# A change to a kernel

A Trainium2 kernel in Tile. Each change is traced through the code before it is run; then its result is given, and at the end why.

## The inputs

From the reference program:

~~~python
D_MODEL = 2048
BATCH = 1
SEQ = 256
DEPTH = 1
N_MIXERS = 4
MEM_LEN = 256
RMS_EPS = 1e-6
NEG = -1e30
BIG = 1e30
SSD_EXPAND = 2
SSD_D_INNER = SSD_EXPAND * D_MODEL
SSD_HEAD_DIM = 64
SSD_N_HEADS = SSD_D_INNER // SSD_HEAD_DIM
SSD_N_GROUPS = 8
SSD_HPG = SSD_N_HEADS // SSD_N_GROUPS
SSD_D_STATE = 128
SSD_CONV = 4
SSD_CHUNK = 128
SSD_CONV_DIM = SSD_D_INNER + 2 * SSD_N_GROUPS * SSD_D_STATE
SSD_IN_DIM = SSD_D_INNER + SSD_CONV_DIM + SSD_N_HEADS
NSA_HEAD_DIM = 128
NSA_N_HEADS = D_MODEL // NSA_HEAD_DIM
NSA_KV_GROUPS = 4
NSA_HPG = NSA_N_HEADS // NSA_KV_GROUPS
NSA_KV_DIM = NSA_KV_GROUPS * NSA_HEAD_DIM
NSA_CMP_BLOCK = 32
NSA_CMP_STRIDE = 16
NSA_CMP_HIDDEN = 256
NSA_SLC_BLOCK = 64
NSA_TOPK = 16
NSA_N_LOCAL = 2
NSA_WINDOW = 512
NSA_Q_BLOCK = 64
NSA_WIN_Q_BLOCK = 128
NSA_IN_DIM = NSA_N_HEADS * NSA_HEAD_DIM + 6 * NSA_KV_DIM + 3 * NSA_N_HEADS
SGU_CHUNK = 128
SGU_WIDTH = 2 * D_MODEL
SGU_GROUPS = 8
SGU_GROUP_DIM = SGU_WIDTH // SGU_GROUPS
XA_HEADS = 4
~~~

The reference program's inputs, by name, type and shape:

~~~text
x: float32 [1, 256, 2048]
mem: float32 [1, 256, 2048]
norm_pre: float32 [1, 3, 2048]
norm_post: float32 [1, 3, 2048]
norm_mem: float32 [1, 2048]
ssd_w_in: float32 [1, 2048, 10304]
ssd_conv_w: float32 [1, 4, 6144]
ssd_conv_b: float32 [1, 6144]
ssd_dt_bias: float32 [1, 64]
ssd_a_log: float32 [1, 64]
ssd_d: float32 [1, 64]
ssd_norm_g: float32 [1, 4096]
ssd_w_out: float32 [1, 4096, 2048]
nsa_w_in: float32 [0, 2048, 5168]
nsa_cmp_pos: float32 [0, 2, 32, 128]
nsa_cmp_w1: float32 [0, 2, 4096, 256]
nsa_cmp_w2: float32 [0, 2, 256, 128]
nsa_w_out: float32 [0, 2048, 2048]
sgu_w_in: float32 [0, 2048, 8192]
sgu_b_in: float32 [0, 8192]
sgu_ln_g: float32 [0, 4096]
sgu_w_spatial: float32 [0, 8, 128, 128]
sgu_b_spatial: float32 [0, 8, 128]
sgu_w_out: float32 [0, 4096, 2048]
pool_w_in: float32 [0, 2048, 2048]
pool_w_group: float32 [0, 4, 512, 512]
pool_scale: float32 [0, 4, 512]
pool_w_out: float32 [0, 2048, 2048]
xa_w_q: float32 [1, 2048, 512]
xa_w_kv: float32 [1, 2048, 1024]
xa_w_o: float32 [1, 512, 2048]
ffn_w_up: float32 [1, 2048, 11264]
ffn_conv_w: float32 [1, 3, 11264]
ffn_conv_b: float32 [1, 11264]
ffn_w_down: float32 [1, 5632, 2048]
~~~

## The kernel

This version passes the check below. Parts that the changes do not touch are left out, as marked.

~~~python
from contextlib import ExitStack
import concourse.bass as bass
import concourse.tile as tile
from concourse import mybir
from concourse._compat import with_exitstack
F32 = mybir.dt.float32
FR = mybir.dt.float32r
I32 = mybir.dt.int32
AF = mybir.ActivationFunctionType
OP = mybir.AluOpType
T = 256
DM = 2048
KD = DM // 128
DI = 4096
NH = 64
# ... lines 16 to 22 left out
GS = 16
# ... lines 24 to 33 left out
        self.lanes, self.pe, self.early, self.late, self.tail, self.opener = [], {}, [], [], [], None
@with_exitstack
def hybrid_layer_kernel(ctx, tc, xT, memT, pvd, alog, w_dt, w_in, w_kv, w_q, w_out, w_o, w_up, w_dn, out):
    nc = tc.nc
    V, S, P, PE = nc.vector, nc.scalar, nc.gpsimd, nc.tensor
    consts = ctx.enter_context(tc.tile_pool(name="consts", bufs=1))
    rawp = ctx.enter_context(tc.tile_pool(name="raw", bufs=RAW_BUFS))
    splitp = ctx.enter_context(tc.tile_pool(name="split", bufs=SPLIT_BUFS))
    psum = ctx.enter_context(tc.tile_pool(name="psum", bufs=1, space=bass.MemoryType.PSUM))
# ... lines 43 to 45 left out
    H = consts.tile([128, KD, 2 * T], FR, name="H")
    G = consts.tile([128, GS, 2 * T], FR, name="G")
# ... lines 48 to 50 left out
    tri = consts.tile([128, 128], F32, name="tri")
    after = consts.tile([128, 128], F32, name="after")
# ... lines 53 to 56 left out
    def col(name, j):
        return pv[:, PV[name] + j:PV[name] + j + 1]
    chunks, hi_t, lo_t, raw_t = [], {}, {}, {}
    state = {"dma": 0, "hi": 0, "lo": 0, "limit": 0}
    def issue_dma(c):
        src, n = chunks[c][:2]
        raw_t[c] = rawp.tile([128, 2048], F32, name="raw")
# ... lines 64 to 70 left out
    def split_hi(c, h):
        kind = chunks[c][2]
        if kind == "dt":
            if h == 0:
                hi = splitp.tile([128, 1024], FR, name="hi")
                lo = splitp.tile([128, 1024], FR, name="lo")
# ... lines 77 to 82 left out
        hi_t[c, h] = splitp.tile([128, 1024], FR, name="hi")
        S.activation(hi_t[c, h][:, :b - a], raw_t[c][:, a:b], AF.Copy)
    def split_lo(c, h):
        kind = chunks[c][2]
# ... lines 87 to 94 left out
        lo_t[c, h] = splitp.tile([128, 1024], FR, name="lo")
# ... lines 96 to 116 left out
    bg = []
    def step(n=1):
        while bg and n:
            if next(bg[0], bg) is bg:
                bg.pop(0)
            else:
                n -= 1
# ... lines 124 to 131 left out
    slots = []
    def new_chunk(src, n, kind="w"):
        chunks.append((src, n, kind))
        return len(chunks) - 1
    def slot():
        slots.append(Slot())
        return len(slots) - 1
# ... lines 139 to 141 left out
    def add_block(src, n, mov, post, lane_of=None):
# ... lines 143 to 147 left out
        PE.matmul(ps, whi, xhi, start=start, stop=False)
        PE.matmul(ps, whi, xlo, start=False, stop=False)
        PE.matmul(ps, wlo, xhi, start=False, stop=stop)
    def hilo(dst, src, scale=None):
        hi, lo = dst
        if scale is None:
            S.activation(hi, src, AF.Copy)
            yield
            V.tensor_tensor(lo, src, hi.bitcast(F32), op=OP.subtract)
        else:
            S.activation(hi, src, AF.Copy, scale=scale)
            yield
            V.scalar_tensor_tensor(lo, src, scale, hi.bitcast(F32), op0=OP.mult, op1=OP.subtract)
    def now(g):
        for _ in g:
            pass
    def halves(t):
        return t[:, 0:T], t[:, T:2 * T]
    class Norm:
        def __init__(self, pool, dim, prior=None, keep=None, name="rb"):
            self.pool, self.dim, self.prior, self.keep, self.name, self.n = pool, dim, prior, keep, name, 0
        def add(self, sq, eng=None, last=False):
            if self.n == 0:
                self.accs = [sq]
            elif last:
                self.accs.append(sq)
# ... lines 174 to 179 stand in the diff
            for t in range(2):
                PE.matmul(self.pss[t][:, 0:1], sq[:, t * 128:(t + 1) * 128], ones, start=(self.n == 0), stop=last)
            self.n += 1
        def pe1(self):
            ps = psum.tile([128, 512], F32, name="ms", bufs=2)
            self.pss = [ps, ps[:, 1:]]
            for t in range(2):
                for i, a in enumerate(self.accs):
                    PE.matmul(ps[:, t:t + 1], a[:, t * 128:(t + 1) * 128], ones, start=(i == 0),
                              stop=(i == len(self.accs) - 1))
            self.root()
        def root(self):
            v = self.pool.tile([128, 2], F32, name="nv", bufs=2)
            r = self.keep if self.keep is not None else self.pool.tile([128, 2], F32, name="nr", bufs=2)
            for t in range(2):
                V.tensor_scalar(v[:, t:t + 1], self.pss[t][:, 0:1], 1.0 / self.dim, EPS if self.prior is None else None,
                                op0=OP.mult, **({"op1": OP.add} if self.prior is None else {}))
            if self.prior is not None:
                q = self.prior
                V.tensor_tensor(v, v, q, op=OP.mult)
                V.tensor_tensor(v, v, q, op=OP.mult)
                V.tensor_scalar(v, v, EPS, None, op0=OP.add)
            P.tensor_tensor(r, v, mhalf, op=OP.pow)
            if self.prior is not None:
                P.tensor_tensor(r, r, self.prior, op=OP.mult)
            self.r = r
        def pe2(self, copy=True):
            ps = psum.tile([128, 512], F32, name="ms", bufs=2)
            for t in range(2):
                PE.transpose(ps[:, t * 128:(t + 1) * 128], self.r[:, t:t + 1].to_broadcast([128, 128]), ident)
            self.wide = ps[:, :T]
            if copy:
                self.rbc = self.pool.tile([128, T], F32, name=self.name, bufs=1 if self.name != "rb" else 2)
                V.tensor_copy(self.rbc, ps[:, :T])
    nc.scalar.dma_start(pv, pvd)
    P.iota(jp, pattern=[[1, 128]], base=0, channel_multiplier=-1)
    V.memset(ones, 1.0)
    V.memset(mhalf, -0.5)
    def make_consts():
        V.tensor_scalar(ident, jp, 0.0, None, op0=OP.is_equal)
        V.tensor_scalar(tri, jp, 0.0, None, op0=OP.is_ge)
        V.tensor_scalar(after, jp, 0.0, None, op0=OP.is_lt)
        V.tensor_tensor(fold, ident[:, 0:64], ident[:, 64:128], op=OP.add)
    phA = ExitStack()
    wA = phA.enter_context(tc.tile_pool(name="wA", bufs=1))
    B = {}
    movG = [G[:, k] for k in range(GS)]
    movH = [H[:, k] for k in range(KD)]
# ... lines 228 to 272 stand in the diff
        for t in range(2):
            PE.matmul(ps[:, t * NH:(t + 1) * NH], B["dtT"][:, t * 128:(t + 1) * 128], fold, start=True, stop=True)
        n = 2 * NH
        w = wA.tile([128, 768], F32, name="D", bufs=2)
        x, a, e, z, z2, p = (w[:, i * n:(i + 1) * n] for i in range(6))
        S.activation(x, ps[:, :n], AF.Copy)
        S.activation(nega, nega, AF.Exp)
        yield
        V.scalar_tensor_tensor(a, x, -1.0, x, op0=OP.mult, op1=OP.min)
        S.activation(e, a, AF.Exp)
        yield
        V.tensor_scalar(a, e, 2.0, None, op0=OP.add)
        V.reciprocal(p, a)
        yield
        V.tensor_tensor(z, e, p, op=OP.mult)
        V.tensor_tensor(z2, z, z, op=OP.mult)
        yield
        V.tensor_scalar(p, z2, 2.0 / 15, None, op0=OP.mult)
        for i in (13, 11, 9, 7, 5, 3):
            V.scalar_tensor_tensor(p, p, 2.0 / i, z2, op0=OP.add, op1=OP.mult)
        V.scalar_tensor_tensor(p, p, 2.0, z, op0=OP.add, op1=OP.mult)
        yield
        dt = dtt.rearrange("p a b -> p (a b)")
        V.scalar_tensor_tensor(dt, x, 0.0, p, op0=OP.max, op1=OP.add)
        B["a"] = a
        for t in range(2):
            V.scalar_tensor_tensor(a[:, t * NH:(t + 1) * NH], dtt[:, t], -1.0, nega, op0=OP.mult, op1=OP.mult)
    def dt3():
        a = B["a"]
        ps = psum.tile([128, 512], F32, name="ms", bufs=2)
        for t in range(2):
# ... lines 304 to 310 stand in the diff
            PE.transpose(ps[0:64, t * 128:(t + 1) * 128], acs[:, t], ident)
        r = wA.tile([64, T], F32, name="rowt", bufs=1)
        S.activation(r, ps[0:64, :T], AF.Copy)
        nc.sync.dma_start(rows_d, r)
    ssd_norm = Norm(wA, DI, keep=ry)
    def conv(ps, blk, dst):
        u = wA.tile([128, T], F32, name="u", bufs=3)
        w = PV["cw"] + 4 * blk
        S.activation(u, ps[:, :T], AF.Identity, bias=col("cb", blk), scale=pv[:, w + 3:w + 4])
        yield
        for j in (2, 1, 0):
            d = 3 - j
            V.scalar_tensor_tensor(u[:, d:], ps[:, :T - d], pv[:, w + j:w + j + 1], u[:, d:],
                                   op0=OP.mult, op1=OP.add)
        S.activation(dst, u, AF.Silu)
    def bc_post(which, blk):
        def post(ps):
            t = wA.tile([128, T], F32, name="xsT", bufs=2)
            yield from conv(ps, blk, t)
            yield
            d = wA.tile([128, 2 * T], FR, name=which, bufs=1)
            yield from hilo(halves(d), t)
            B[which] = d
        return post
    def cb_mm(g):
        def fn():
            ps = psum.tile([128, 512], F32, name="ms", bufs=2)
            b, c = B["BT"], B["CT"]
# ... lines 339 to 348 stand in the diff
        def fn():
            r = wA.tile([128, 2, T], F32, name="rows", bufs=3)
            src = rows_d[2 * i:2 * i + 2]
            nc.sync.dma_start(r, bass.AP(tensor=src.tensor, offset=src.offset, ap=[[0, 128], [T, 2], [1, T]]))
            B["rows", i] = r
        return fn
    def decay(i):
        def fn():
            r = B.pop(("rows", i))
            d = wA.tile([128, 768], F32, name="D", bufs=2)
# ... lines 359 to 376 stand in the diff
            B["M", i] = (mh, ml)
        return fn
    def xs_post(i):
        def post(ps):
            t = wA.tile([128, T], F32, name="xsT", bufs=2)
            yield from conv(ps, i, t)
            B["xsT", i] = t
        return post
    def xs_tr(i):
        def fn():
            t = B["xsT", i]
            ps = psum.tile([128, 512], F32, name="pt", bufs=1)
            for j in range(2):
                PE.transpose(ps[:, j * 128:(j + 1) * 128], t[:, j * 128:(j + 1) * 128], ident)
            B["pt", i] = ps
        return fn
    def xdt(i):
        def fn():
            ps = B.pop(("pt", i))
            f = wA.tile([128, T], F32, name="xd", bufs=1)
            V.tensor_tensor(f.rearrange("p (a h c) -> p a h c", a=2, h=2),
                            ps[:, :T].rearrange("p (a h c) -> p a h c", a=2, h=2),
                            dtt[:, :, 2 * i:2 * i + 2, None].to_broadcast([128, 2, 2, 64]), op=OP.mult)
            d = wA.tile([128, 2 * T], FR, name="xdr", bufs=1)
            yield from hilo(halves(d), f)
            B["xd", i] = d
        return fn
    def y_mm(i):
        def fn():
            mh, ml = B.pop(("M", i))
            d = B.pop(("xd", i))
            ps = psum.tile([128, 512], F32, name="py", bufs=1)
            mm3(ps[:, :], d[:, 0:128], d[:, 256:384], mh[:, 0:512], ml[:, 0:512], True, False)
            mm3(ps[:, 256:512], d[:, 128:256], d[:, 384:512], mh[:, 512:768], ml[:, 512:768], False, True)
            B["y", i] = ps
        return fn
    def z_post(i):
        def post(ps):
            t = wA.tile([128, T], F32, name="sz", bufs=2)
            S.activation(t, ps[:, :T], AF.Silu)
            B["sz", i] = t
        return post
    def y_post(i):
        def fn():
            y = B.pop(("y", i)).rearrange("p (a h l) -> p a h l", a=2, h=2)
            x = B.pop(("xsT", i)).rearrange("p (a l) -> p a l", a=2)
            sz = B.pop(("sz", i))
            t = wA.tile([128, T], F32, name="yt", bufs=1)
            t3 = t.rearrange("p (a l) -> p a l", a=2)
            for h in range(2):
                q = slice(64 * h, 64 * h + 64)
                V.scalar_tensor_tensor(t3[q], x[q], pv[q, PV["dsk"] + i:PV["dsk"] + i + 1], y[q, :, h],
                                       op0=OP.mult, op1=OP.add)
# ... lines 430 to 437 stand in the diff
        if kind == "pe":
            x.pe.setdefault(k, []).append(fn)
        else:
            getattr(x, kind).append(fn)
    order = []
    for g in range(NG):
        order += [("C", g), ("B", g)]
        if g == 0:
            order.append(("dt", 0))
        if g == NG // 2:
            order += [("wo", j) for j in range(KD)]
        for i in range(4 * g, 4 * g + 4):
            order += [("x", i), ("z", i)]
    order += [("wo2", j) for j in range(KD)]
    def wout_post(half, j):
        def post(ps):
            if half == 0:
                S.activation(m[:, j], ps[:, :T], AF.Copy)
# ... lines 456 to 503 stand in the diff
                r = s + 2 if i == 0 else s - 1
                hook(r, "early", load_rows(i))
                hook(r, "early", load_rows(i + 1))
                hook(s + 1 + d, "early", decay(i))
                hook(s + 1 + d, "early", decay(i + 1))
            if i < 2:
                hook(s + 2, "pe", xs_tr(i), 4 if i == 0 else 12)
                hook(s + 2, "late", xdt(i))
                hook(s + 3 if i == 0 else s + 2, "late", mk_m(i))
                hook(s + 4 if i == 0 else s + 3, "pe", y_mm(i), 6 if i == 0 else 10)
                hook(s + 4 if i == 0 else s + 3, "late", y_post(i))
            elif i < NP - 1:
                hook(s + 2, "early", mk_m(i))
                hook(s + 2, "pe", xs_tr(i), 4)
                hook(s + 2, "late", xdt(i))
                hook(s + 3, "pe", y_mm(i), 6)
                hook(s + 3, "late", y_post(i))
            else:
                hook(s + 1, "pe", xs_tr(i), 14)
                hook(s + 1, "late", mk_m(i))
                hook(s + 1, "late", xdt(i))
# ... lines 525 to 536 stand in the diff
        wB = B["wB"] = ctx.enter_context(tc.tile_pool(name="wB", bufs=1))
        B["x"] = wB.tile([128, KD, T], F32, name="x", bufs=1)
        B["n1"] = Norm(wB, DM, prior=ry)
        B["nm"] = Norm(wB, DM, name="rmem")
        B["K"] = B["o"] = wB.tile([128, XH, 2 * T], FR, name="KT", bufs=1)
        B["V"] = wB.tile([128, XH, 2, 2, 128], FR, name="Vt", bufs=1)
        for j in range(4):
            load_t(B["x"], memT, j)
# ... lines 545 to 571 stand in the diff
            wB = B["wB"]
            t = wB.tile([128, T], F32, name="ev", bufs=2)
            V.tensor_tensor(t, ps[:, :T], B["nm"].rbc, op=OP.mult)
            B["vT", h] = t
        return post
    def k_post(h):
        def post(ps):
            t = B["wB"].tile([128, T], F32, name="ev", bufs=2)
            V.tensor_tensor(t, ps[:, :T], B["nm"].rbc, op=OP.mult)
            yield from hilo(halves(B["K"][:, h]), t)
        return post
    def v_tr(h):
        def fn():
            t = B.pop(("vT", h))
            ps = psum.tile([128, 512], F32, name="pt", bufs=1)
            for j in range(2):
                PE.transpose(ps[:, j * 128:(j + 1) * 128], t[:, j * 128:(j + 1) * 128], ident)
            p3 = ps[:, :T].rearrange("p (a b) -> p a b", b=128)
            yield from hilo((B["V"][:, h, 0], B["V"][:, h, 1]), p3)
        return fn
    def q_post(h):
        def post(ps):
# ... lines 594 to 600 stand in the diff
    SC = 128 ** -0.5
    def s_mm(h):
        def fn():
            q = B.pop(("q", h))
            ps = psum.tile([128, 512], F32, name="py", bufs=1)
            for t in range(2):
                mm3(ps[:, t * T:(t + 1) * T], q[:, t * 128:(t + 1) * 128], q[:, T + t * 128:T + (t + 1) * 128],
                    B["K"][:, h, 0:T], B["K"][:, h, T:], True, True)
            B["s", h] = ps
        return fn
    def smax(h):
        def fn():
            wB = B["wB"]
            s3 = B.pop(("s", h)).rearrange("p (t k) -> p t k", t=2)
            mx = wB.tile([128, 2], F32, name="mx", bufs=2)
            sm = wB.tile([128, 2], F32, name="sm", bufs=2)
            yield
            V.tensor_reduce(mx, s3, axis=mybir.AxisListType.X, op=OP.max)
            V.tensor_scalar(mx, mx, -SC, None, op0=OP.mult)
            p = wB.tile([128, 2, T], F32, name="p", bufs=1)
            for t in range(2):
                S.activation(p[:, t], s3[:, t], AF.Exp, bias=mx[:, t:t + 1], scale=SC, accum_out=sm[:, t:t + 1])
            yield
            V.reciprocal(sm, sm)
            for t in range(2):
                V.tensor_scalar(p[:, t], p[:, t], sm[:, t:t + 1], None, op0=OP.mult)
            B["p", h] = p
        return fn
    def p_tr(h):
        def fn():
            p = B.pop(("p", h))
            wB = B["wB"]
            ps = psum.tile([128, 512], F32, name="ms", bufs=2)
            for mt in range(2):
                for t in range(2):
                    PE.transpose(ps[:, mt * T + t * 128:mt * T + (t + 1) * 128], p[:, t, mt * 128:(mt + 1) * 128],
                                 ident)
            pt = wB.tile([128, 2, 2 * T], FR, name="pT", bufs=1)
            yield from hilo((pt[:, 0], pt[:, 1]), ps)
            B["pT", h] = pt
        return fn
    def o_mm(h):
        def fn():
            pt = B.pop(("pT", h))
            v = B["V"]
            ps = psum.tile([128, 512], F32, name="pt", bufs=1)
            for mt in range(2):
                mm3(ps[:, :T], v[:, h, 0, mt], v[:, h, 1, mt], pt[:, 0, mt * T:(mt + 1) * T],
                    pt[:, 1, mt * T:(mt + 1) * T], mt == 0, mt == 1)
            B["op", h] = ps
        return fn
    def o_post(h):
        def fn():
            yield from hilo(halves(B["o"][:, h]), B.pop(("op", h))[:, :T])
        return fn
    at = {}
    for kind, h in (("k", 0), ("k", 1), ("k", 2), ("k", 3), ("v", 0), ("v", 1), ("q", 0), ("q", 1), ("q", 2), ("v", 2),
                    ("q", 3), ("v", 3)):
        if kind == "k":
            at[kind, h] = add_block(w_kv[h], 2048, movH, k_post(h))
        elif kind == "v":
            at[kind, h] = add_block(w_kv[XH + h], 2048, movH, v_post(h))
        else:
            at[kind, h] = add_block(w_q[h], 2048, movG, q_post(h))
    s_k0, s_q0, s_wo = at["k", 0], at["q", 0], at["v", 3] + 1
    hook(s_k0, "pe", lambda: B["nm"].pe1(), 2)
    hook(s_k0, "pe", lambda: B["n1"].pe1(), 6)
    hook(s_k0, "pe", lambda: B["nm"].pe2(), 7)
# ... lines 669 to 677 stand in the diff
    hook(s_q0, "early", lambda: step(10 ** 6))
    hook(s_q0, "pe", lambda: B["n2"].pe1(), 12)
    hook(s_q0, "pe", lambda: B["n2"].pe2(), 16)
    for h in range(XH):
        s = at["q", h]
        hook(s + 1, "pe", s_mm(h), 6)
        hook(s + 1, "late", smax(h))
# ... lines 685 to 688 left out
        else:
            hook(s + 1, "tail", p_tr(h))
    for h in range(XH):
        hook(at["v", h] + 1, "pe", v_tr(h), 2)
    hook(s_wo, "pe", o_mm(XH - 1), 6)
    hook(s_wo, "pe", o_post(XH - 1), 7)
# ... lines 695 to 705 stand in the diff
        def __getitem__(self, k):
            return B["o"][:, k]
        def __len__(self):
            return XH
    for j in range(KD):
        if j % 4 == 0:
            c = new_chunk(w_o[j // 4], 2048)
        s = s_wo if 0 < j < 4 else slot()
        slots[s].lanes.append((c, 4 * (j % 4), MovO(), wo_post(j), None))
    def fconv(ps, blk, dst_name, silu):
        wB = B["wB"]
        t = wB.tile([128, T], F32, name="ev", bufs=2)
        V.tensor_tensor(t, ps[:, :T], B["n4"].rbc, op=OP.mult)
        u = wB.tile([128, T], F32, name="fu", bufs=2)
        w = PV["fw"] + 3 * blk
        S.activation(u, t, AF.Identity, bias=col("fb", blk), scale=pv[:, w + 2:w + 3])
        yield
        for j in (1, 0):
            d = 2 - j
            V.scalar_tensor_tensor(u[:, d:], t[:, :T - d], pv[:, w + j:w + j + 1], u[:, d:],
                                   op0=OP.mult, op1=OP.add)
        if silu:
            s = wB.tile([128, T], F32, name="sg", bufs=2)
            S.activation(s, u, AF.Silu)
            return s
        return u
    def gate_post(f):
        def post(ps):
            B["gate", f] = yield from fconv(ps, f, "sg", True)
        return post
    def val_post(f):
        def post(ps):
            u = yield from fconv(ps, NF + f, "uv", False)
            V.tensor_tensor(u, u, B.pop(("gate", f)), op=OP.mult)
            yield from hilo(halves(G[:, f % GS]), u)
        return post
    def dn_post(si, j):
        def post(ps):
            wB = B["wB"]
            if si == 0:
                S.activation(m[:, j], ps[:, :T], AF.Copy)
                return
            V.tensor_tensor(m[:, j], ps[:, :T], m[:, j], op=OP.add)
# ... lines 749 to 757 stand in the diff
    first_up = len(slots)
    def add_up(f):
        nonlocal up_no
        if f == 0:
            s = add_block(w_up[up_no], 2048, movH, gate_post(f))
            add_block(w_up[up_no + 1], 2048, movH, val_post(f), lane_of=s)
        else:
            add_block(w_up[up_no], 2048, movH, gate_post(f))
            add_block(w_up[up_no + 1], 2048, movH, val_post(f))
# ... lines 767 to 769 left out
    for si, (f0, f1) in enumerate(SETS):
        while done < min(f1 + 1, NF):
            add_up(done)
            done += 1
        for j in range(KD):
            add_block(w_dn[si][j], (f1 - f0) * 128, [G[:, f % GS] for f in range(f0, f1)], dn_post(si, j))
    def chain3():
# ... lines 777 to 790 stand in the diff
        raw_t[c] = rawp.tile([128, 2048], F32, name="raw")
        for h in range(2):
            hi_t[c, h] = splitp.tile([128, 1024], FR, name="hi")
# ... lines 794 to 814 stand in the diff
        need = max(ln[0] for ln in s.lanes) + 1
        state["limit"] = 2 * min(ln[0] for ln in s.lanes) + SPLIT_BUFS
        if hk.opener:
            for ln, ps in prev:
                run(ln[3], ps)
            prev = []
            for fn in hk.pe.pop(0, []):
                run(fn)
            hk.opener()
        split_upto(2 * need)
        for ln, ps in prev:
            if ln[3]:
# ... lines 827 to 836 stand in the diff
        hooks = dict(hk.pe)
        for k in range(nk):
            for ln, ps in zip(lanes, pss):
                for kk in sorted(hooks):
                    if kk <= cnt:
# ... lines 842 to 852 stand in the diff
        prev = list(zip(lanes, pss))
        for fn in hk.late + hk.tail:
            run(fn)
        hi_upto(state["limit"])
        split_upto(state["limit"] - 1)
    for ln, ps in prev:
        run(ln[3], ps)
    n5, wB = B["n5"], B["wB"]
# ... lines 861 to 870 stand in the diff
    def blocks(w, cols):
        k, n = w.shape
        return np.ascontiguousarray(w.reshape(k // 128, 128, n // cols, cols).transpose(2, 1, 0, 3))
    def vec(v):
        return np.asarray(v).reshape(-1, 128).T
    f = {}
    for n, v in (("xT", a["x"]), ("memT", a["mem"])):
        f[n] = np.ascontiguousarray(v[0].T.reshape(KD, 128, T).transpose(1, 0, 2))
    cw = a["ssd_conv_w"][0]
    fw = a["ffn_conv_w"][0]
    dtb = np.zeros((128, 1), np.float32)
    dtb[:NH, 0] = a["ssd_dt_bias"][0]
    f["pvd"] = np.ascontiguousarray(np.concatenate([
# ... lines 884 to 886 left out
        fw.reshape(3, 2 * NF, 128).transpose(2, 1, 0).reshape(128, -1), vec(a["ffn_conv_b"][0]), dtb], axis=1))
    f["alog"] = np.ascontiguousarray(a["ssd_a_log"][0].reshape(1, NH))
# ... lines 889 to 930 left out
~~~

## The check

Each version is built for the chip and then run in the instruction-level simulator with its race detector on. The run must end, and the outputs must be finite and agree with the reference within bounds. A version can fail by a data race, a semaphore race, a deadlock, NaN or inf, wrong values, a read of memory that it has not written, or a refusal by the build. The simulator fills memory that was never written with NaN and refuses most reads of bytes that still belong to an earlier tile. Tile gives a tile its slot at its first write; tiles of one tag take their slots in the order in which the code first writes them, while other ready work may be reordered; a deadlock over slots is found when the kernel is built. The race detector takes semaphore waits and drains, with what follows from them, as order. Queue order serves between TensorE's matmuls and transposes, except in the row-tile case below; on another engine it does not order a compute instruction's write after an earlier compute instruction's read, whatever the distance. It also counts as data races, when nothing orders them, two engines on one PSUM bank and 32-partition quadrant, reads included; two matmuls from different row tiles of one tiling mode into one bank and quadrant; and two Pool instructions in which different Q7 cores both read or both write the same 16 partitions, the cores being counted from each operand's start partition. A wait on an engine's compute instruction covers its earlier compute instructions. Most reads of SBUF or PSUM bytes last written under another tensor's name are refused, padding included.

## Change 1, to the kernel above

~~~diff
--- before.py
+++ after.py
@@ -174,6 +174,8 @@
             else:
                 (eng or V).tensor_tensor(self.accs[0], self.accs[0], sq, op=OP.add)
             self.n += 1
+        def split(self):
+            self.accs = [self.accs[0][:, 0], self.accs[0][:, 1]]
         def pe_add(self, sq, last):
             if self.n == 0:
                 self.pss = [psum.tile([128, 512], F32, name="ms", bufs=2) for _ in range(2)]
@@ -228,45 +230,36 @@
     x_norm = Norm(wA, DM, name="rx")
     def load_t(dst, src, j):
         nc.sync.dma_start(dst[:, 4 * j:4 * j + 4], src[:, 4 * j:4 * j + 4])
-    def x_sq():
-        acc = wA.tile([128, 768], F32, name="D", bufs=2)[:, :512]
-        for j in range(8):
-            sq = acc if j == 0 else wA.tile([128, 2, T], F32, name="rows", bufs=3).rearrange("p a b -> p (a b)")
-            S.activation(sq.rearrange("p (a b) -> p a b", b=T), m[:, 2 * j:2 * j + 2], AF.Square)
-            if j:
-                V.tensor_tensor(acc, acc, sq, op=OP.add)
-        V.tensor_tensor(acc[:, :T], acc[:, :T], acc[:, T:], op=OP.add)
-        x_norm.add(acc[:, :T])
-    def x_h():
-        for k in range(KD):
-            t = wA.tile([128, T], F32, name="u", bufs=3)
-            V.scalar_tensor_tensor(t, m[:, k], col("pre", k), x_norm.rbc, op0=OP.mult, op1=OP.mult)
-            yield from hilo(halves(H[:, k]), t)
-    def scaled(post):
-        def fn(ps):
-            t = wA.tile([128, T], F32, name="yt", bufs=1)
-            V.tensor_tensor(t, ps[:, :T], x_norm.rbc, op=OP.mult)
-            yield
-            g = post(t)
-            if g is not None:
-                yield from g
-        return fn
+    def pair(k, t=None):
+        return (m if t is None else t)[:, 2 * k:2 * k + 2]
+    def x_sq(j):
+        sq = wA.tile([128, 2, T], F32, name="rows", bufs=3)
+        S.activation(sq, pair(j), AF.Square)
+        for k in range(2 * j, 2 * j + 2):
+            V.tensor_scalar(m[:, k], m[:, k], col("pre", k), None, op0=OP.mult)
+        for k in range(2):
+            x_norm.pe_add(sq[:, k], j == KD // 2 - 1 and k == 1)
+    def x_h(j):
+        def fn():
+            V.tensor_tensor(pair(j), pair(j), wide(x_norm.rbc), op=OP.mult)
+            now(hilo((pair(j, H)[:, :, 0:T], pair(j, H)[:, :, T:]), pair(j)))
+        return fn
+    def wide(rbc):
+        return rbc[:, None, :].to_broadcast([128, 2, T])
     dtt = wA.tile([128, 2, NH], F32, name="dtt", bufs=1)
     acs = wA.tile([128, 2, NH], F32, name="acs", bufs=1)
-    rem = wA.tile([128, NH], F32, name="rem", bufs=1)
+    nrem = wA.tile([128, NH], F32, name="rem", bufs=1)
     nega = wA.tile([128, NH], F32, name="nega", bufs=1)
     rows_d = dram.tile([NH, T], F32, name="rows_d")
-    def dt_lane():
-        ps = psum.tile([128, 512], F32, name="pj", bufs=4)
-        for k in range(KD):
-            w = (hi_t if k < 8 else lo_t)[c_dt, 0][:, (k % 8) * 128:(k % 8 + 1) * 128]
-            PE.matmul(ps[:, :T], w, G[:, k, 0:T], start=(k == 0), stop=False)
-            PE.matmul(ps[:, :T], w, G[:, k, T:2 * T], start=False, stop=(k == KD - 1))
-        B["dtp"] = ps
-    def dt1():
+    def dt_mm(c):
+        def fn(ps, k):
+            w = (hi_t if k < 8 else lo_t)[c, 0][:, (k % 8) * 128:(k % 8 + 1) * 128]
+            PE.matmul(ps[:, :T], w, H[:, k, 0:T], start=(k == 0), stop=False)
+            PE.matmul(ps[:, :T], w, H[:, k, T:], start=False, stop=(k == KD - 1))
+        return fn
+    def dt_post(ps):
         t = wA.tile([128, T], F32, name="u", bufs=3)
-        V.tensor_tensor(t, B["dtp"][:, :T], x_norm.rbc, op=OP.mult)
-        S.activation(t, t, AF.Identity, bias=col("dtb", 0))
+        S.activation(t, ps[:, :T], AF.Identity, bias=col("dtb", 0))
         B["dtT"] = t
     def dt2():
         ps = psum.tile([128, 512], F32, name="ms", bufs=2)
@@ -304,7 +297,7 @@
             PE.matmul(ps[:, t * NH:(t + 1) * NH], tri, a[:, t * NH:(t + 1) * NH], start=True, stop=True)
         PE.matmul(ps[:, 2 * NH:3 * NH], after, a[:, :NH], start=True, stop=True)
         V.tensor_copy(acs.rearrange("p a b -> p (a b)"), ps[:, :2 * NH])
-        S.activation(rem, ps[:, 2 * NH:3 * NH], AF.Copy)
+        S.activation(nrem, ps[:, 2 * NH:3 * NH], AF.Copy, scale=-1.0)
     def dt4():
         ps = psum.tile([128, 512], F32, name="ms", bufs=2)
         for t in range(2):
@@ -339,10 +332,11 @@
             for st, (o, l0) in enumerate(((0, 0), (256, 128))):
                 bh, bl = b[:, st * 128:(st + 1) * 128], b[:, T + st * 128:T + (st + 1) * 128]
                 mm3(ps[:, o:o + T - l0], bh, bl, c[:, l0:T], c[:, T + l0:], True, True)
-            cb = wA.tile([128, 3, 128], F32, name="cbm", bufs=2)
+            cb = wA.tile([128, 3, 2, 128], F32, name="cbm", bufs=2)
             p3 = ps[:, :384].rearrange("p (a b) -> p a b", b=128)
-            V.tensor_tensor(cb[:, 0:3:2], p3[:, 0:3:2], tri[:, None, :].to_broadcast([128, 2, 128]), op=OP.mult)
-            S.activation(cb[:, 1], p3[:, 1], AF.Copy)
+            for h in range(2):
+                V.tensor_tensor(cb[:, 0:3:2, h], p3[:, 0:3:2], tri[:, None, :].to_broadcast([128, 2, 128]), op=OP.mult)
+                S.activation(cb[:, 1, h], p3[:, 1], AF.Copy)
             B["cb", g] = cb
         return fn
     def load_rows(i):
@@ -359,18 +353,17 @@
             d4 = d.rearrange("p (a h l) -> p a h l", a=3, h=2)
             for h in range(2):
                 j = 2 * i + h
-                V.tensor_scalar(d4[:, 0, h], r[:, h, 0:128], acs[:, 0, j:j + 1], 0.0, op0=OP.subtract, op1=OP.min)
-                V.tensor_scalar(d4[:, 1, h], r[:, h, 128:], rem[:, j:j + 1], 0.0, op0=OP.add, op1=OP.min)
-                V.tensor_scalar(d4[:, 2, h], r[:, h, 128:], acs[:, 1, j:j + 1], 0.0, op0=OP.subtract, op1=OP.min)
-            S.activation(d, d, AF.Exp)
+                S.activation(d4[:, 0, h], r[:, h, 0:128], AF.Relu, bias=acs[:, 0, j:j + 1], scale=-1.0)
+                S.activation(d4[:, 1, h], r[:, h, 128:], AF.Relu, bias=nrem[:, j:j + 1], scale=-1.0)
+                S.activation(d4[:, 2, h], r[:, h, 128:], AF.Relu, bias=acs[:, 1, j:j + 1], scale=-1.0)
+            S.activation(d, d, AF.Exp, scale=-1.0)
             B["D", i] = d
         return fn
     def mk_m(i):
         def fn():
             d = B.pop(("D", i))
-            d4 = d.rearrange("p (a h l) -> p a h l", a=3, h=2)
-            cb = B["cb", i // 4]
-            V.tensor_tensor(d4, d4, cb[:, :, None, :].to_broadcast([128, 3, 2, 128]), op=OP.mult)
+            cb = B["cb", i // 4].rearrange("p a h l -> p (a h l)")
+            V.tensor_tensor(d, d, cb, op=OP.mult)
             mh = wA.tile([128, 768], FR, name="Mh", bufs=1)
             ml = wA.tile([128, 768], FR, name="Ml", bufs=1)
             yield from hilo((mh, ml), d)
@@ -430,8 +423,9 @@
             V.tensor_tensor(t, t, sz, op=OP.mult)
             yield from hilo(halves(G[:, i % GS]), t, col("ng", i))
             sq = wA.tile([128, T], F32, name="sqy", bufs=2)
-            P.tensor_tensor(sq, t, t, op=OP.mult)
-            ssd_norm.add(sq, P)
+            S.activation(sq, t, AF.Square)
+            yield
+            ssd_norm.add(sq)
         return fn
     def hook(s, kind, fn, k=None):
         x = sl(s)
@@ -456,48 +450,35 @@
                 return
             V.tensor_tensor(m[:, j], ps[:, :T], m[:, j], op=OP.add)
             for jj in (() if j < 2 else (0, 1, 2) if j == 2 else (j,)):
-                sq = B["wB"].tile([128, T], F32, name="sqB" if jj else "accB", bufs=2)
+                sq = B["wB"].tile([128, T], F32, name="sqB" if jj else "accB", bufs=2 if jj else 1)
                 S.activation(sq, m[:, jj], AF.Square)
+                S.activation(m[:, jj], m[:, jj], AF.Copy, scale=col("post", jj))
+                yield
                 B["n1"].add(sq, last=jj == KD - 1)
         return post
     pos = {}
     for kind, i in order:
-        pos[kind, i] = pos["C", 0] if (kind, i) == ("B", 0) else slot()
+        pos[kind, i] = 0 if kind in ("B", "dt") and i == 0 else slot()
     def lane(s, src, n, mov, post):
         c = new_chunk(src, n)
         slots[s].lanes.append((c, 0, mov, post, None))
-    first_h = pos["z", 1]
-    wrapped = {}
-    def mov_post(s, key, post):
-        if s >= first_h:
-            return movH, post
-        if s > pos["dt", 0]:
-            return movG, scaled(post)
-        wrapped[key] = scaled(post)
-        return movG, lambda ps: B.__setitem__(key, ps)
     blk_no = 0
     for kind, i in order:
         s = pos[kind, i]
         if kind in ("C", "B"):
             blk = 32 + (8 if kind == "C" else 0) + i
-            lane(s, w_in[blk_no], 2048, *mov_post(s, ("ps", kind), bc_post(kind + "T", blk)))
+            lane(s, w_in[blk_no], 2048, movH, bc_post(kind + "T", blk))
             blk_no += 1
             if kind == "B":
-                hook(s + 2, "pe", cb_mm(i), 8 if i == 0 else 2)
+                hook(s + 2, "pe", cb_mm(i), 2)
         elif kind == "dt":
             c_dt = new_chunk(w_dt, 1024, "dt")
-            slots[s].lanes.append((c_dt, 0, None, None, dt_lane))
-            hook(s, "pe", x_norm.pe1, 0)
-            hook(s, "pe", x_norm.pe2, 0)
-            hook(s, "late", lambda: bg.append(x_h()))
-            for q in ("C", "B"):
-                hook(s, "late", lambda q=q: wrapped["ps", q](B.pop(("ps", q))))
-            hook(s + 1, "early", dt1)
-            hook(s + 1, "pe", dt2, 10)
-            hook(s + 2, "pe", dt3, 6)
-            hook(s + 2, "pe", dt4, 13)
+            slots[s].lanes.append((c_dt, 0, movH, dt_post, dt_mm(c_dt)))
+            hook(s + 1, "pe", dt2, 8)
+            hook(s + 2, "pe", dt3, 4)
+            hook(s + 2, "pe", dt4, 11)
         elif kind == "x":
-            lane(s, w_in[blk_no], 2048, *mov_post(s, None, xs_post(i)))
+            lane(s, w_in[blk_no], 2048, movH, xs_post(i))
             blk_no += 1
             d = 2 if i < 2 else 0
             if i % 2 == 0:
@@ -525,12 +506,11 @@
                 hook(s + 2, "pe", y_mm(i), 6)
                 hook(s + 2, "pe", y_post(i), 7)
         elif kind == "z":
-            lane(s, w_in[blk_no], 2048, *mov_post(s, None, z_post(i)))
+            lane(s, w_in[blk_no], 2048, movH, z_post(i))
             blk_no += 1
         else:
             half = 0 if kind == "wo" else 1
             lane(s, w_out[half * KD + i], 2048, movG, wout_post(half, i))
-    hook(first_h, "early", lambda: step(10 ** 6))
     w2_0 = pos["wo2", 0]
     def open_b():
         phA.close()
@@ -545,27 +525,34 @@
         bg.append(mem_job())
     def mem_job():
         wB = B["wB"]
-        for k in range(KD):
-            x = B["x"][:, k]
-            yield from hilo(halves(H[:, k]), x, col("gmem", k))
-            sq = wB.tile([128, T], F32, name="sqB" if k else "accB", bufs=2)
+        for j in range(KD // 2):
+            x = pair(j, B["x"])
+            for k in range(2):
+                yield from hilo(halves(H[:, 2 * j + k]), x[:, k], col("gmem", 2 * j + k))
+            sq = wB.tile([128, 2, T], F32, name="sq2" if j else "acc2", bufs=2 if j else 1)
             S.activation(sq, x, AF.Square)
-            B["nm"].add(sq, P)
-            if k % 4 == 3:
-                load_t(B["x"], xT, k // 4)
+            yield
+            B["nm"].add(sq)
+            if j % 2:
+                load_t(B["x"], xT, j // 2)
+        B["nm"].split()
     open_slot = w2_0 + 2
     hook(open_slot, "pe", ssd_norm.pe1, 0)
     sl(open_slot).opener = open_b
     hook(w2_0 + KD - 1, "late", lambda: step(10 ** 6))
-    def res_block(k, gpost, rbc, gpre, dst):
+    def res_pair(j, rbc, gpre, dst):
         wB = B["wB"]
-        x = B["x"][:, k]
-        t = wB.tile([128, T], F32, name="rt", bufs=2)
-        V.scalar_tensor_tensor(t, m[:, k], col("post", gpost * KD + k), rbc, op0=OP.mult, op1=OP.mult)
-        (P if k % 2 else V).tensor_tensor(x, x, t, op=OP.add)
-        yield from hilo(halves(dst[:, k]), x, col("pre", gpre * KD + k))
-        sq = wB.tile([128, T], F32, name="accB" if k == 0 else "sqB", bufs=2)
+        x = pair(j, B["x"])
+        V.tensor_tensor(pair(j), pair(j), wide(rbc), op=OP.mult)
+        V.tensor_tensor(x, x, pair(j), op=OP.add)
+        his = [hilo(halves(dst[:, 2 * j + k]), x[:, k], col("pre", gpre * KD + 2 * j + k)) for k in range(2)]
+        for h in his:
+            next(h)
+        sq = wB.tile([128, 2, T], F32, name="acc2" if j == 0 else "sq2", bufs=2 if j else 1)
         S.activation(sq, x, AF.Square)
+        yield
+        for h in his:
+            now(h)
         return sq
     def v_post(h):
         def post(ps):
@@ -594,7 +581,7 @@
             wB = B["wB"]
             t = wB.tile([128, T], F32, name="ev", bufs=2)
             V.tensor_tensor(t, ps[:, :T], B["n2"].rbc, op=OP.mult)
-            q = wB.tile([128, 2 * T], FR, name="q", bufs=2)
+            q = wB.tile([128, 2 * T], FR, name="q", bufs=1)
             yield from hilo(halves(q), t)
             B["q", h] = q
         return post
@@ -669,9 +656,10 @@
     hook(s_k0, "pe", lambda: B["n1"].pe2(), 12)
     def res1():
         B["n2"] = Norm(B["wB"], DM)
-        for k in range(KD):
-            sq = yield from res_block(k, 0, B["n1"].rbc, 1, G)
-            B["n2"].add(sq, P)
+        for j in range(KD // 2):
+            sq = yield from res_pair(j, B["n1"].rbc, 1, G)
+            B["n2"].add(sq)
+        B["n2"].split()
     hook(s_k0, "late", lambda: bg.append(res1()))
     for s in range(s_k0, s_q0 - 1):
         hook(s, "late", lambda: step(4))
@@ -695,11 +683,12 @@
     def wo_post(j):
         def post(ps):
             wB = B["wB"]
-            sq = wB.tile([128, T], F32, name="accB" if j == 0 else "sqB", bufs=2)
+            sq = wB.tile([128, T], F32, name="accB" if j == 0 else "sqB", bufs=2 if j else 1)
             if j == 0:
                 B["n3"] = Norm(wB, DM)
             S.activation(sq, ps[:, :T], AF.Square)
-            S.activation(m[:, j], ps[:, :T], AF.Copy)
+            S.activation(m[:, j], ps[:, :T], AF.Copy, scale=col("post", KD + j))
+            yield
             B["n3"].add(sq, last=j == KD - 1)
         return post
     class MovO:
@@ -749,9 +738,10 @@
             if si == len(SETS) - 1:
                 if j == 0:
                     B["n5"] = Norm(wB, DM)
-                sq = wB.tile([128, T], F32, name="accB" if j == 0 else "sqB", bufs=2)
+                sq = wB.tile([128, T], F32, name="accB" if j == 0 else "sqB", bufs=2 if j else 1)
                 S.activation(sq, m[:, j], AF.Square)
                 S.activation(m[:, j], m[:, j], AF.Copy, scale=col("post", 2 * KD + j))
+                yield
                 B["n5"].add(sq, last=j == KD - 1)
         return post
     up_no = 0
@@ -777,14 +767,20 @@
         B["n3"].pe1()
         B["n3"].pe2()
         B["n4"] = Norm(B["wB"], DM)
-    def res2(k):
-        def fn():
-            B["sq", k] = yield from res_block(k, 1, B["n3"].rbc, 2, H)
+    def res2(j):
+        def fn():
+            B["sq", j] = yield from res_pair(j, B["n3"].rbc, 2, H)
+        return fn
+    def res2_sum(j):
+        def fn():
+            sq = B.pop(("sq", j))
+            for k in range(2):
+                B["n4"].pe_add(sq[:, k], j == KD // 2 - 1 and k == 1)
         return fn
     hook(first_up, "pe", chain3, 0)
-    for k in range(KD):
-        hook(first_up, "pe", res2(k), 2 * k)
-        hook(first_up, "pe", lambda k=k: B["n4"].pe_add(B.pop(("sq", k)), k == KD - 1), 2 * k + 2)
+    for j in range(KD // 2):
+        hook(first_up, "pe", res2(j), 4 * j)
+        hook(first_up, "pe", res2_sum(j), 4 * j + 4)
     hook(first_up, "pe", lambda: B["n4"].root(), 2 * KD)
     hook(first_up, "pe", lambda: B["n4"].pe2(), 2 * KD)
     for c in (0, 1):
@@ -794,21 +790,26 @@
             lo_t[c, h] = splitp.tile([128, 1024], FR, name="lo")
     for j in range(4):
         load_t(m, xT, j)
+    for j in range(4):
         for c in (0, 1):
             nc.sync.dma_start(raw_t[c][:, 512 * j:512 * (j + 1)], chunks[c][0][:, 512 * j:512 * (j + 1)])
-        if j == 0:
-            nc.scalar.dma_start(nega, bass.AP(tensor=alog.tensor, offset=alog.offset, ap=[[0, 128], [1, NH]]))
+    nc.scalar.dma_start(nega, bass.AP(tensor=alog.tensor, offset=alog.offset, ap=[[0, 128], [1, NH]]))
     state.update(dma=2, hi=4, lo=4)
     dma_upto(3)
     make_consts()
-    for j in range(4):
-        for k in range(4 * j, 4 * j + 4):
-            now(hilo(halves(G[:, k]), m[:, k], col("pre", k)))
+    for j in range(KD // 2):
+        x_sq(j)
+    x_norm.root()
+    x_norm.pe2()
+    def w_first(j):
         for c in (0, 1):
             q = slice(512 * (j % 2), 512 * (j % 2) + 512)
-            hi, lo = hi_t[c, j // 2][:, q], lo_t[c, j // 2][:, q]
-            now(hilo((hi, lo), raw_t[c][:, 512 * j:512 * (j + 1)]))
-    x_sq()
+            now(hilo((hi_t[c, j // 2][:, q], lo_t[c, j // 2][:, q]), raw_t[c][:, 512 * j:512 * (j + 1)]))
+    w_first(0)
+    for j in range(KD // 2):
+        hook(0, "pe", x_h(j), 6 * j)
+        if j in (1, 3, 5):
+            hook(0, "pe", lambda j=j: w_first(j // 2 + 1), 6 * j)
     prev = []
     for i, s in enumerate(slots):
         hk = sl(i)
@@ -827,10 +828,7 @@
                 run(ln[3], ps)
         for fn in hk.early:
             run(fn)
-        for ln in s.lanes:
-            if ln[4]:
-                ln[4]()
-        lanes = [ln for ln in s.lanes if not ln[4]]
+        lanes = s.lanes
         nk = max([len(ln[2]) for ln in lanes], default=0)
         cnt = 0
         pss = [psum.tile([128, 512], F32, name="pj", bufs=4) for _ in lanes]
@@ -842,11 +840,14 @@
                         for fn in hooks.pop(kk):
                             run(fn)
                 c, off, mov = ln[0], ln[1], ln[2]
+                cnt += 1
+                if ln[4]:
+                    ln[4](ps, k)
+                    continue
                 x = mov[k]
                 n = len(mov)
                 mm3(ps[:, :T], w_part(c, off + k, 0), w_part(c, off + k, 1), x[:, 0:T], x[:, T:2 * T],
                     k == 0, k == n - 1)
-                cnt += 1
         for kk in sorted(hooks):
             for fn in hooks[kk]:
                 run(fn)
@@ -861,10 +862,9 @@
     n5.pe1()
     n5.pe2(copy=False)
     for j in range(KD // 2):
-        k = slice(2 * j, 2 * j + 2)
-        V.tensor_tensor(m[:, k], m[:, k], n5.wide[:, None, :].to_broadcast([128, 2, T]), op=OP.mult)
-        (P if j in (0, 2, 4) else V).tensor_tensor(m[:, k], B["x"][:, k], m[:, k], op=OP.add)
-        nc.sync.dma_start(out[:, k], m[:, k])
+        V.tensor_tensor(pair(j), pair(j), wide(n5.wide), op=OP.mult)
+        V.tensor_tensor(pair(j), pair(j, B["x"]), pair(j), op=OP.add)
+        nc.sync.dma_start(pair(j, out), pair(j))
 def _layout(inp):
     import numpy as np
     a = {k: np.asarray(v) for k, v in inp.items()}
~~~

### Trace

1. The diff in order.
   - `Norm.split` turns one `[128,2,T]` accumulator into two views.
   - `x_sq(j)`, `x_h(j)`, `pair` and `wide` replace the whole-tensor x norm. They touch `m`, `H`, tag `rows` and both `ms` banks.
   - `dt_mm`/`dt_post` replace `dt_lane`/`dt1`, and dt becomes a third lane of slot 0 reading `H`.
   - `rem` becomes `nrem`, with scale -1.
   - `cbm` grows to `[128,3,2,128]`; `decay` moves to ScalarE; `mk_m` goes flat.
   - `y_post` squares on ScalarE and adds on VectorE.
   - `wout_post`, `wo_post` and `dn_post` scale `m` by `post` and yield; `accB` drops to one slot.
   - `mov_post`, `wrapped` and their hooks go; dt hooks move to slots 1 and 2.
   - `mem_job` and `res_pair` work on pairs (`acc2`, `sq2`); `q` drops to one slot.
   - `res2`/`res2_sum` go on hooks 4j and 4j+4.
   - The prologue leaves weight splits to `w_first`, hooked in slot 0.
   - The lane loop calls `ln[4](ps, k)`; the output loop uses VectorE only.

2. x norm. `x_sq(0)` squares `m[:,0:2]` into `rows`, then VectorE rewrites `m[:,0]` and `m[:,1]` times `pre`. That write follows a read of the same tile, which Tile orders. `pe_add` runs 16 times: start at n=0, stop at j=7, k=1. Each call writes one column in each of two `ms` banks, so neither group's `first_mm` clears the other, which is the per-bank zero region in the Trainium skill's PSUM page. `root` reads both before `pe2` takes an `ms` slot. `ident` comes from `make_consts()`, called earlier. The squares precede the `pre` scaling, so the mean is that of x.

3. Is H written before it is read in slot 0? With three lanes `cnt` is 3k at the first lane. `x_h(j)` sits at 6j, that is k=2j, and writes H[2j] and H[2j+1]. First: cnt 0, H[0..1]. Middle: j=4, cnt 24, k=8, H[8..9]. Last: j=7, cnt 42, k=14, H[14..15]. `hilo` is drained by `now`, so hi and lo precede the matmul. The destination slices are `[128,2,T]`, matching the source. This closes.

4. Weights. `w_first(0)` covers k 0 to 3 before the loop. The hooks call `w_first(1)` at cnt 6 (k=2, needed at 4), `w_first(2)` at cnt 18 (k=6, needed at 8) and `w_first(3)` at cnt 30 (k=10, needed at 12). Every part is written in time.

5. Can the split slots deadlock? `split_upto(2 * need)` with need=3 now splits the dt chunk at the start of slot 0, before `w_first(2)` first writes `hi_t[0,1]` and `hi_t[1,1]`. First-write order is (0,0), (1,0), dt, (0,1), (1,1). With only four slots, (1,1) would wait for (0,0), last read at k=7. That matmul needs H[7], from `x_h(3)`, hooked at cnt 18 ahead of `w_first(2)`. So TensorE reaches k=7 without (1,1), and k=8 waits only for a split that can then start. The `lo` order is the same. No cycle with four or more.

6. Raw slots: does the dt split wait on something behind it? `dma_upto(3)` asks for chunk 2, and its split on ScalarE now precedes `w_first(3)`, the last reader of raw 0. With three raw slots chunk 2 has its own. `RAW_BUFS` is in left-out lines, so this stays a residual risk.

7. dt data. Chunks are C=0, B=1, dt=2; lane 5-tuples carry `dt_mm(c_dt)` in field 4, and `movH` gives 16 trips. `continue` comes after `cnt += 1`. `dt_post` runs from `prev` in slot 1 and `dt2` at cnt 8 there; `dt4` writes `rows_d` in slot 2, and `load_rows(0)` reads it early in slot 3 (x0 is slot 1, r=3). `cb_mm(0)` is in slot 2, after the slot-1 posts. `pj`: three tiles plus one in slot 1, four in all. Tag `u` carries C, B and dt in its three slots; dt's is freed by `dt2`.

8. Decay. Relu(acs−r) followed by Exp with scale -1 gives exp(min(r−acs,0)); the middle block has bias −rem, giving exp(min(r+rem,0)). Both equal the old form. The (a h l) order of `cb` and `d` agrees, each 768 wide, and all six `cb` blocks are written (a=0 and 2 by VectorE, a=1 by ScalarE, for both h). `nrem` is written in `dt3`.

9. Post scaling. `wout_post` squares `m[:,jj]`, then scales it; jj takes 0, 1, 2 at j=2 and then j, so all 16 are scaled once. `wo_post` squares PSUM and stores with `post` at KD+j. `res_pair` multiplies by rbc only, consistent with the old product.

10. Do the new yields drop an `add` before `pe1`? The body of `run` is left out. The earlier `res2(k)` at 2k yielded between hi and lo and had to finish before the matmul at the same count, so `run` completes a generator. The n5 adds therefore precede `n5.pe1()`.

11. Pairs. `nm.split()` ends `mem_job`, flushed by `step(10 ** 6)` at w2_0+15, before `nm.pe1`. `n2.split()` is flushed early in s_q0, before cnt 12. `acc2` in one slot: the mem tile is released at `nm.pe1`, cnt 2 of s_k0, and `res1` starts late in that slot; `res2`'s comes after `n2.pe1`. `accB`: n1, n3 and n5 each end before the next. In `first_up` with two lanes, `res2(j)` at 4j is k=2j; `res2_sum(j)` stands ahead of `res2(j+1)` at 4j+4; at 32 the sum, `root` and `pe2` follow in order. `load_t` at j=1 reloads blocks 0 to 3, already read.

12. `q` in one slot: `s_mm(0)` reads it in slot q0+1 at cnt 6, and `q_post(1)` writes in the following slot. Space: wA grows by 3 KiB. wB: +6 (`acc2`, `sq2`) −2 (`rt`) −2 (`q`) −1 (`accB`) = +1 KiB. `RAW_BUFS`, `SPLIT_BUFS` and NF are hidden, so no total can be formed.

13. Engine legality: GpSimd still has no PSUM operand, and two-input VectorE instructions take at most one PSUM input (`n5.wide` with SBUF `m`). The engine moves are between tracked tiles.

14. Weighing: no printed line yields a certain fault. The riskiest new access is TensorE's read of `H` and late split halves in slot 0, closed by hooks at 6j against cnt=3k. Hidden buffer counts and space leave some doubt. The forecast is a pass.

Verdict before the run: it passes the check (chance of passing: 77 in 100).

### Result

The version passed the check.

## Why change 1 passed

A near version produced NaN or inf:

~~~text
NonfiniteError: dt.float32@rows_691_set:[[512, 128], [1, 128]]_acted has 3 nonfinite elements, 0.018310546875%
~~~

From that version to this one:

~~~diff
--- before.py
+++ after.py
@@ -249,6 +249,5 @@
     dtt = wA.tile([128, 2, NH], F32, name="dtt", bufs=1)
     acs = wA.tile([128, 2, NH], F32, name="acs", bufs=1)
-    nacs = wA.tile([128, 2, NH], F32, name="nacs", bufs=1)
-    rem = wA.tile([128, NH], F32, name="rem", bufs=1)
+    nrem = wA.tile([128, NH], F32, name="rem", bufs=1)
     nega = wA.tile([128, NH], F32, name="nega", bufs=1)
     rows_d = dram.tile([NH, T], F32, name="rows_d")
@@ -299,6 +298,5 @@
         PE.matmul(ps[:, 2 * NH:3 * NH], after, a[:, :NH], start=True, stop=True)
         V.tensor_copy(acs.rearrange("p a b -> p (a b)"), ps[:, :2 * NH])
-        V.tensor_scalar(nacs.rearrange("p a b -> p (a b)"), ps[:, :2 * NH], -1.0, None, op0=OP.mult)
-        S.activation(rem, ps[:, 2 * NH:3 * NH], AF.Copy)
+        S.activation(nrem, ps[:, 2 * NH:3 * NH], AF.Copy, scale=-1.0)
     def dt4():
         ps = psum.tile([128, 512], F32, name="ms", bufs=2)
@@ -356,7 +354,8 @@
             for h in range(2):
                 j = 2 * i + h
-                S.activation(d4[:, 0, h], r[:, h, 0:128], AF.Exp, bias=nacs[:, 0, j:j + 1])
-                S.activation(d4[:, 1, h], r[:, h, 128:], AF.Exp, bias=rem[:, j:j + 1])
-                S.activation(d4[:, 2, h], r[:, h, 128:], AF.Exp, bias=nacs[:, 1, j:j + 1])
+                S.activation(d4[:, 0, h], r[:, h, 0:128], AF.Relu, bias=acs[:, 0, j:j + 1], scale=-1.0)
+                S.activation(d4[:, 1, h], r[:, h, 128:], AF.Relu, bias=nrem[:, j:j + 1], scale=-1.0)
+                S.activation(d4[:, 2, h], r[:, h, 128:], AF.Relu, bias=acs[:, 1, j:j + 1], scale=-1.0)
+            S.activation(d, d, AF.Exp, scale=-1.0)
             B["D", i] = d
         return fn
@@ -365,5 +364,5 @@
             d = B.pop(("D", i))
             cb = B["cb", i // 4].rearrange("p a h l -> p (a h l)")
-            V.scalar_tensor_tensor(d, d, 1.0, cb, op0=OP.min, op1=OP.mult)
+            V.tensor_tensor(d, d, cb, op=OP.mult)
             mh = wA.tile([128, 768], FR, name="Mh", bufs=1)
             ml = wA.tile([128, 768], FR, name="Ml", bufs=1)
~~~

The place most easily broken is `decay`. `r` minus `acs` is positive wherever the column index lies before the row index, because the cumulated decay falls with position. The old kernel clamped with `op1=OP.min` against 0.0 before the Exp. Here `AF.Relu` with `scale=-1.0` and bias `acs` gives max(acs−r, 0), and `S.activation(d, d, AF.Exp, scale=-1.0)` then sees an exponent of at most 0. With `nrem` the middle block has the same form. No element can exceed 1, and `cb` zeroes the unused triangle of the diagonal blocks.

The near version ran Exp on `r` plus `nacs` unclamped and took the minimum with 1.0 afterwards, in `scalar_tensor_tensor`. The message counts 3 nonfinite elements; 3 of 128·128 = 16384 is 0.018310546875%. Its partition step of 512 is one row of the `rows` tile (2·256), while `D` has 768, so it points to an activation reading `r`. It does not name the block. A diagonal block is likely, since in the middle one both terms are non-positive.

The deciding rule is the check's: inf on the way fails. A later minimum comes too late for it; whether a chip's final output would suffer was not run.

The trace in hindsight. The forecast was right. Step 8 decided it: it derives exp(min(r−acs,0)) and exp(min(r+rem,0)), which is the property that holds. It closes the equality with the old form but does not ask what Exp would do without the clamp, so the overflow risk shown by the near version is met only implicitly. Steps 5 and 6 lean on left-out lines (`SPLIT_BUFS`, `RAW_BUFS`, the split functions), step 10 infers the behaviour of the left-out `run`, and step 12 could form no space total. The pass settles those doubts for the build and the simulator: no slot deadlock, space suffices, and the yields lose no accumulation.

To carry over. When a change moves a clamp across an Exp, check that the exponent is still bounded before the Exp, in the masked triangle too, because the check refuses inf on the way even if a later minimum and mask would remove it.
